# A change to a kernel

A Trainium2 kernel in Tile for eight cores. Each change is traced through the code before it is run; then its result is given, and at the end why.

## The inputs

From the reference program:

~~~python
D_MODEL = 1024
BATCH = 1
SEQ = 512
DEPTH = 1
CHUNK = 64
POOL_WINDOWS = (2, 4, 8, 16)
POOL_GROUPS = len(POOL_WINDOWS)
D_POOL = D_MODEL // 2
POOL_GC = D_POOL // POOL_GROUPS
RWKV_HEAD = 64
D_RWKV = D_MODEL
RWKV_HEADS = D_RWKV // RWKV_HEAD
D_DECAY_LORA = 64
D_AAA_LORA = 64
D_GATE_LORA = 160
D_FF = 4 * D_MODEL
N_BRANCH = 2
D_SHIFTED = 3 * D_RWKV + D_DECAY_LORA + D_AAA_LORA + D_GATE_LORA
D_IN = D_POOL + D_SHIFTED + N_BRANCH * D_MODEL
SHIFT_SPLITS = (D_RWKV, 2 * D_RWKV, 3 * D_RWKV, 3 * D_RWKV + D_DECAY_LORA,
                3 * D_RWKV + D_DECAY_LORA + D_AAA_LORA)
ALPHA = (2 * DEPTH) ** 0.25
BETA = (8 * DEPTH) ** -0.25
LN_EPS = 1e-5
GN_EPS = 64e-5
kernel_name = "hybrid_pool_rwkv7_adaln_deepnorm"
_drawn_inputs = setup_float32
def setup_float32(seed: int = 0) -> dict:
    key = jax.random.key(0)
    ks = jax.random.split(key, 28)
    L = DEPTH
    def nrm(k, shape, scale):
        return jax.random.normal(k, shape, jnp.float32) * scale
    return {
        "x": nrm(ks[0], (BATCH, SEQ, D_MODEL), 1.0),
        "c": nrm(ks[1], (BATCH, D_MODEL), 1.0),
        "w_ada": nrm(ks[2], (L, D_MODEL, 6 * D_MODEL), 0.5 * D_MODEL ** -0.5),
        "b_ada": nrm(ks[3], (L, 6 * D_MODEL), 0.02),
        "w_in": nrm(ks[4], (L, D_MODEL, D_IN), D_MODEL ** -0.5),
        "mu_shift": jax.random.uniform(ks[5], (L, D_SHIFTED), jnp.float32),
        "pool_mix": nrm(ks[6], (L, POOL_GROUPS, POOL_GC, POOL_GC), POOL_GC ** -0.5),
        "pool_scale": 1.0 + nrm(ks[7], (L, D_POOL), 0.1),
        "w_pool_up": nrm(ks[8], (L, D_POOL, D_MODEL), D_POOL ** -0.5),
        "w0": jax.random.uniform(ks[9], (L, D_RWKV), jnp.float32, -4.0, 1.0),
        "w_decay_up": nrm(ks[10], (L, D_DECAY_LORA, D_RWKV), 0.5 * D_DECAY_LORA ** -0.5),
        "a0": nrm(ks[11], (L, D_RWKV), 0.5),
        "w_aaa_up": nrm(ks[12], (L, D_AAA_LORA, D_RWKV), 0.5 * D_AAA_LORA ** -0.5),
        "w_gate_up": nrm(ks[13], (L, D_GATE_LORA, D_RWKV), D_GATE_LORA ** -0.5),
        "k_k": 0.85 + nrm(ks[14], (L, D_RWKV), 0.05),
        "k_a": 1.0 + nrm(ks[15], (L, D_RWKV), 0.05),
        "r_k": nrm(ks[16], (L, RWKV_HEADS, RWKV_HEAD), 0.1),
        "gn_g": 1.0 + nrm(ks[17], (L, D_RWKV), 0.05),
        "gn_b": nrm(ks[18], (L, D_RWKV), 0.02),
        "w_rwkv_up": nrm(ks[19], (L, D_RWKV, D_MODEL), D_RWKV ** -0.5),
        "w_out": nrm(ks[20], (L, D_MODEL, D_MODEL), BETA * D_MODEL ** -0.5),
        "ln1_g": 1.0 + nrm(ks[21], (L, D_MODEL), 0.05),
        "ln1_b": nrm(ks[22], (L, D_MODEL), 0.02),
        "w_ff1": nrm(ks[23], (L, D_MODEL, D_FF), D_MODEL ** -0.5),
        "w_ff2": nrm(ks[24], (L, D_FF, D_MODEL), BETA * D_FF ** -0.5),
        "ln2_g": 1.0 + nrm(ks[25], (L, D_MODEL), 0.05),
        "ln2_b": nrm(ks[26], (L, D_MODEL), 0.02),
    }
def setup_float32(seed=0):
    import zlib
    import numpy as np
    out = dict(_drawn_inputs(seed))
    spreads = {}
    factors = {'w_decay_up': 5.059,
     'k_k': 8.0,
     'k_a': 5.424,
     'gn_g': 7.825,
     'gn_b': 28.394,
     'ln1_b': 2.713,
     'ln2_b': 2.806,
     'pool_scale': 3.348}
    for name, (base, spread) in spreads.items():
        noise = np.random.default_rng([zlib.crc32(name.encode()), seed]).standard_normal(out[name].shape)
        drawn = base * np.exp(spread * noise) if base else spread * noise
        out[name] = __import__('jax').numpy.asarray(drawn.astype(out[name].dtype))
    for name, factor in factors.items():
        out[name] = (out[name] * factor).astype(out[name].dtype)
    return out
def setup_inputs():
    return {k: jnp.asarray(v).astype(jnp.bfloat16) for k, v in setup_float32(0).items()}
~~~

## The kernel

This version passes the check below. Parts that the changes do not touch are left out, as marked.

~~~python
import math
import numpy as np
import concourse.bass as bass
import concourse.tile as tile
from concourse import mybir
from concourse.libnrt import PhysicalAddress, logical_to_physical_core_id
from concourse.kernels.custom_comms.operand import get_peer_info
AF = mybir.ActivationFunctionType
ALU = mybir.AluOpType
BF = mybir.dt.bfloat16
F32 = mybir.dt.float32
AX = ("core_a", "core_b", "hbm")
GROUPS = [list(range(8))]
ALPHA = 2.0 ** 0.25
LN_EPS = 1e-5
GN_EPS = 64e-5
E05 = math.exp(-0.5)
NBIAS = 8
def input_shard_spec():
    return {
        "c": (None, AX),
        "w_ada": (None, AX, None),
        "w0": (None, AX), "a0": (None, AX), "k_k": (None, AX), "k_a": (None, AX),
        "r_k": (None, AX, None), "gn_g": (None, AX), "gn_b": (None, AX),
        "w_decay_up": (None, None, AX), "w_aaa_up": (None, None, AX), "w_gate_up": (None, None, AX),
        "w_ff1": (None, None, AX), "w_ff2": (None, AX, None),
    }
# ... lines 28 to 50 left out
    def __init__(self, t, q):
        self.t, self.q = t, q
    def __getitem__(self, parts):
        return self.t[parts, self.q, :]
class _Ordered:
    def __init__(self, tc, eng):
        self.tc, self.eng, self.on, self.last = tc, eng, False, None
    def __getattr__(self, name):
        f = getattr(self.eng, name)
        def call(*a, **k):
            r = f(*a, **k)
            if self.on and hasattr(r, "ins"):
                if self.last is not None:
                    self.tc.add_manual_dep(r.ins, self.last.ins.name, mybir.DependencyInfo(mybir.DependencyClass.NoSync, mybir.DependencyReason.DATA), reason="issue order")
                self.last = r
            return r
        return call
def kernel(tc, ins, outs):
# ... lines 69 to 86 left out
    SY = nc.sync
    V, S_, T_, P_ = (_Ordered(tc, e) for e in (nc.vector, nc.scalar, nc.tensor, nc.gpsimd))
    def ordered(on):
        for e in (V, S_, T_):
            e.on = on
    from contextlib import ExitStack
    with tc.sbuf_pool(name="keep", bufs=1) as keep, tc.psum_pool(name="ps", bufs=1) as pp:
# ... lines 94 to 96 left out
        def sb(shape, dt=BF, tag=None, bufs=1):
            cnt[0] += 1
            if tag:
                return cur[0].tile(shape, dt, name=f"t{cnt[0]}", tag=tag, bufs=bufs)
            return cur[0].tile(shape, dt, name=f"t{cnt[0]}")
        def kp(shape, dt=BF):
            cnt[0] += 1
            return keep.tile(shape, dt, name=f"k{cnt[0]}")
        def ps(shape, dt=F32):
            cnt[0] += 1
            return pp.tile(shape, dt, name=f"p{cnt[0]}", tag="ps", bufs=8)
        def const(val):
            t = kp([128, 1], F32)
            P_.memset(t[:], val)
            return t
        pid_s = SY.partition_id()
        pid_a = nc.scalar.partition_id()
        def after(d, *gates):
            for g in gates:
                if g is not None:
                    tc.add_manual_dep(d.ins, g.ins.name, mybir.DependencyInfo(mybir.DependencyClass.Sync, mybir.DependencyReason.DATA), reason="load order")
            return d
        prb = sb([51, 128])
        P_.memset(prb[:], 0.0)
        P_.dma_start(out=prb[0:48, :], in_=ins["b_ada"][0].rearrange("(a c) -> a c", a=48))
        P_.dma_start(out=prb[48:50, :], in_=ins["mu_shift"][0][3072:3328].rearrange("(a c) -> a c", a=2))
        P_.dma_start(out=prb[50:51, 0:32], in_=ins["mu_shift"][0:1, 3328:3360])
# ... lines 124 to 126 left out
        S_.dma_start(out=wada[:], in_=ins["w_ada"][0][:, 0:2048])
        ident = kp([128, 128])
        S_.dma_start(out=ident[:], in_=t_ident[:, :])
# ... lines 130 to 148 left out
        NCB = 512 + 8 * 64 + 128
# ... lines 150 to 155 left out
        wada2 = [sb([128, 2048]), sb([128, 2048])]
        wru = kp([128, 8, 1024])
        wout = kp([128, 8, 1024])
        wf1 = kp([128, 8, 512])
        wf2 = kp([128, 4, 1024])
        SY.dma_start(out=hm, in_=t_inv[bass.ds(pid_s, 1), :].to_broadcast([128, 1]))
        def loads1(gate):
            def ld(**kw):
                return after(SY.dma_start(**kw), gate)
            ld(out=wlo[:, 5:8, 0:288], in_=lo_src[:, 5:8])
            ld(out=wk, in_=dcols(512 + 1024))
        def loads1b(gate):
            def ld(**kw):
                return after(SY.dma_start(**kw), gate)
            ld(out=wda[0:64, :], in_=ins["w_decay_up"][0])
            ld(out=wda[64:128, :], in_=ins["w_aaa_up"][0])
            ld(out=cb[:, 0:128], in_=t_cb[:, 0:128])
        def loads2(gate):
            hist = [None, None, None]
            def ld(**kw):
                d = after(SY.dma_start(**kw), gate, hist[-3])
                hist.append(d)
            def small(**kw):
                after(SY.dma_start(**kw), gate)
# ... lines 180 to 209 left out
        def gather(dst, src, pattern, rearr=False):
            with tc.collective(replica_groups=GROUPS, shared_outs=[dst], sems=1) as cc:
                (r,) = cc.sems
                if rearr:
                    inc = cc.remote_dma_broadcast_einops(dst, src, remote_sem=r, rearrange=pattern)
                else:
                    inc = cc.remote_dma_broadcast_einops(dst, src, remote_sem=r, repeat=pattern)
                cc.wait_inc(r, inc, acquire=[dst])
# ... lines 218 to 222 left out
        S_.dma_start(out=prow[0:3, :], in_=ins["mu_shift"][0][0:3072].rearrange("(s c) -> s c", s=3)[:, bass.ds(pid_a * 128, 128)])
# ... lines 224 to 227 left out
        V.tensor_tensor(out=cond[:], in0=ch[:], in1=cT[:], op=ALU.mult)
        def modpart(wcol, n):
            p = ps([128, 512])
            for j in range(n):
                T_.matmul(p[:, j:j + 1], lhsT=wcol(j), rhs=cond[:], start=True, stop=True)
            part = sb([128, n], F32)
            loads1(V.tensor_copy(part[:], p[:, 0:n]))
            allp = sb([128, 8, n], F32)
            gather(allp[:], part[:], "R p f -> S p R f")
            return allp
        def modsum(allp, n):
            tot = sb([128, n], F32)
            V.tensor_reduce(out=tot[:], in_=allp[:].rearrange("p r j -> p j r"), axis=mybir.AxisListType.X, op=ALU.add)
            return tot
# ... lines 242 to 244 left out
        BY_ACT = (3, 6, 7)
        BY_DVE = (0, 1, 2, 4, 5)
# ... lines 247 to 265 left out
        V.scalar_tensor_tensor(out=sc1[:], in0=mod1[:, 8:16], scalar=1.0, in1=bada(1), op0=ALU.add, op1=ALU.add)
        sh1 = sb([128, 8], F32)
        V.tensor_tensor(out=sh1[:], in0=mod1[:, 0:8], in1=bada(0), op=ALU.add)
# ... lines 269 to 273 left out
        def own(b, act):
            if act:
                return S_.activation(hmod[:, b, :], pxo(b), AF.Identity, bias=sh1[:, b:b + 1], scale=sc1[:, b:b + 1])
            else:
                V.tensor_scalar(out=hmod[:, b, :], in0=pxo(b), scalar1=sc1[:, b:b + 1], scalar2=sh1[:, b:b + 1], op0=ALU.mult, op1=ALU.add)
# ... lines 279 to 287 left out
        V.tensor_tensor(out=hh[:], in0=pxh[:], in1=bc16(sc1[:]), op=ALU.mult)
        S_.copy(hown[:, :, 16:80], hmod[:])
        V.tensor_tensor(out=hh[:], in0=hh[:], in1=bc16(sh1[:]), op=ALU.add)
        V.tensor_scalar(out=omul[:], in0=pcb[:, 48:51], scalar1=-1.0, scalar2=1.0, op0=ALU.mult, op1=ALU.add)
# ... lines 292 to 294 left out
        def xo_evac():
            S_.activation(xo[:, 0:3], pxoh[0][:, 0:3], AF.Copy, scale=ALPHA)
            S_.activation(xo[:, 4:6], pxoh[0][:, 3:5], AF.Copy, scale=ALPHA)
            S_.activation(xo[:, 3:4], pxoh[1][:, 0:1], AF.Copy, scale=ALPHA)
            S_.activation(xo[:, 6:8], pxoh[1][:, 1:3], AF.Copy, scale=ALPHA)
# ... lines 300 to 320 left out
        V.tensor_scalar(out=omu[:], in0=pc[:, 0:16], scalar1=-1.0, scalar2=1.0, op0=ALU.mult, op1=ALU.add)
        V.tensor_scalar(out=oka[:], in0=col(6), scalar1=-1.0, scalar2=1.0, op0=ALU.mult, op1=ALU.add)
        V.tensor_tensor(out=kk2[:], in0=col(5), in1=col(5), op=ALU.mult)
# ... lines 324 to 330 left out
        HF = (0, 1)
# ... lines 332 to 334 left out
        def proj(w, hf, ks=range(8), p=None):
            p = ps([128, 256]) if p is None else p
            for k in ks:
                T_.matmul(p[:], lhsT=w[:, k, :], rhs=hTh[k // 4][:, hf * 4:hf * 4 + 4, k % 4, :], start=k == 0, stop=k == 7)
            return p
# ... lines 340 to 343 left out
        VEC = lambda n, dt=BF, tag=None: [[half(dt, tag and f"{tag}{i}{f}") for f in HF] for i in range(n)]
# ... lines 345 to 347 left out
        def shift_s(p, t, i, hf):
            S_.activation(t[:, 1 + 256 * hf:257 + 256 * hf], p[:], AF.Copy, scale=col(i))
        def shift_all(p, t, i):
            S_.activation(t[:, 1:513], p[:], AF.Copy, scale=col(i))
        def shift_v(p, t, i, hf, o):
            V.scalar_tensor_tensor(out=fl(o), in0=p, scalar=omu[:, i:i + 1], in1=t[:, hsl(hf)], op0=ALU.mult, op1=ALU.add)
        ksq, kk, km, rinv, rim = VEC(5, tag="sv")
        k0, v0, r0, sa, k2, E3, kkn, at, bn, bt, kt, rt, bp, kq, dP = VEC(15)
# ... lines 356 to 366 left out
        def gates_gen():
            for s in range(2):
                for hf in HF:
# ... lines 370 to 374 left out
                    def ev(p=p, s=s, hf=hf):
                        x = sb([128, 256], F32, tag="gx", bufs=4)
                        V.tensor_scalar(out=x[:], in0=p[:], scalar1=-80.0, scalar2=None, op0=ALU.max)
                        sigq.append(lambda: S_.activation(x[:], x[:], AF.Exp, scale=-1.0))
                        sigq.append(lambda: S_.activation(x[:], x[:], AF.Ln, bias=c_one[:]))
                        sigq.append(lambda: S_.activation(gsd[:, hf * 4:hf * 4 + 4, s, :], x[:].rearrange("p (a b) -> p a b", b=64), AF.Exp, scale=-1.0))
                    yield ev
        gates = gates_gen()
        def sig(n=1):
            for _ in range(n):
                if sigq:
                    sigq.pop(0)()
        def fill_gates(n=1):
            for _ in range(n):
                ev = next(gates, None)
                if ev:
                    ev()
        def prod(hf, n):
            if n == 1:
                V.scalar_tensor_tensor(out=fl(kkn[hf]), in0=fl(rinv[hf]), scalar=1e12, in1=fl(kk[hf]), op0=ALU.min, op1=ALU.mult)
            elif n == 2:
                V.tensor_tensor(out=fl(bn[hf]), in0=fl(kkn[hf]), in1=fl(sa[hf]), op=ALU.mult)
            elif n == 3:
                V.tensor_tensor(out=bt[hf][:], in0=bn[hf][:], in1=E3[hf][:], op=ALU.mult)
            else:
                V.tensor_tensor(out=at[hf][:], in0=kkn[hf][:], in1=E1[hf][:, :, 0:64], op=ALU.mult)
        gs = sb([128, 512])
        def gate(pg, f):
            T_.matmul(pg[:, hsl(f)], lhsT=wg[:, 0, :], rhs=loa12[:, f * 4:f * 4 + 4, 0, :], start=True, stop=False)
            T_.matmul(pg[:, hsl(f)], lhsT=wg[0:32, 1, :], rhs=loa12[0:32, f * 4:f * 4 + 4, 1, :], start=False, stop=True)
# ... lines 405 to 413 left out
        for hf in HF:
            S_.activation(fl(sgz[hf]), pz[hf][:], AF.Sigmoid, bias=col(3))
        for hf in HF:
            S_.activation(fl(sa[hf]), pa[hf][:], AF.Sigmoid, bias=col(4))
            if hf == 0:
                shift_s(pk[1], tA, 1, 1)
        S_.preload_act_table_set("natural_log_exp_and_others")
        pn = [ps([128, 256]) for _ in HF]
        V.tensor_scalar(out=tA[:, 1:257], in0=pk[0][:], scalar1=col(1), scalar2=None, op0=ALU.mult)
# ... lines 423 to 443 left out
        def a_ln(hf):
            S_.activation(lnn[hf][:], pn[hf][:], AF.Ln, bias=c_nb[:], scale=2.0 ** 30)
        def a_rinv(hf):
            S_.activation(fl(rinv[hf]), lnn[hf][:], AF.Exp, bias=c_15[:], scale=-0.5)
        def a_e1(hf):
            return S_.activation(E1[hf][:, :, 1:65], L[hf][:], AF.Exp, scale=-E05)
        def a_e3(hf):
            S_.activation(fl(E3[hf]), fl(L[hf]), AF.Exp, scale=E05)
# ... lines 452 to 483 left out
        filler = fill_gen()
        def fill(n=1):
            for _ in range(n):
                next(filler, None)
        def big(w, nm):
            for h in range(4):
                ld(out=w[:, h * 2:h * 2 + 2], in_=ins[nm][0][h * 256:(h + 1) * 256].rearrange("(k p) c -> p k c", p=128))
        big(wru, "w_rwkv_up")
        big(wout, "w_out")
        HS = (slice(0, 64), slice(64, 128))
        def hps(dt=F32):
            return ps([128, 4, 64], dt)
        def pairs(hf, terms, dt=F32):
            p = hps(dt)
            for c in range(4):
                for h in range(2):
                    for i, (l, r) in enumerate(terms):
                        T_.matmul(p[HS[h], c, :], lhsT=l(h, c), rhs=r(h, c), start=i == 0, stop=i == len(terms) - 1)
            return p
        tm = lambda t: (lambda h, c: t[HS[h], c, :])
        idm = lambda h, c: ident[HS[h], HS[h]]
        def evac(p, eng, rot=True):
            o = sb([128, 4, 64], tag="ev", bufs=16) if rot else half()
            if eng is S_:
                S_.copy(o[:], p[:])
            else:
                V.tensor_copy(o[:], p[:])
            return o
        def trans(hf, src):
            p = hps(BF)
            for c in range(4):
                for h in range(2):
                    T_.transpose(p[HS[h], c, :], src[HS[h], c, :], ident[HS[h], HS[h]])
            return p
        Nn, NT, Gm, P4, ID8 = VEC(5, tag="sv")
        DT, D, E1T, E2T, FT, P2, X1, X2 = VEC(8)
        for f in HF:
            P_.memset(X1[f][:], 0.0)
            P_.memset(X2[f][:], 0.0)
        def vadd(o, p, other):
            V.tensor_tensor(out=o[:], in0=p[:], in1=other, op=ALU.add)
            return o
        def vmask(o, p, m):
            V.tensor_tensor(out=o[:], in0=p[:], in1=bc4(m), op=ALU.mult)
            return o
        def pl_(o, a, b, op=ALU.mult):
            P_.tensor_tensor(out=o[:], in0=a[:], in1=b, op=op)
        pc2 = kp([128, 64], F32)
        col2 = lambda i: pc2[:, i:i + 1]
        def params():
            ptr2 = ps([128, 128], BF)
            T_.transpose(ptr2[:], prow2[:], ident[:])
            S_.copy(pc2[:], ptr2[:, 0:64])
        gg = sb([128, 512])
        bv = [half(), half()]
        bb = [half(), half()]
        rkm = sb([128, 128])
        rk = [half(), half()]
        D2, D2T, D4, D4T, W1, U0, QT, vt, akT, att, akv, btt, ktt, rbT, rkT = ([None, None] for _ in range(15))
        part2 = sb([128, 32], F32)
        allp2 = kp([128, 8, 32], F32)
        def mod_part2():
            p = ps([128, 32])
            for j in range(32):
                T_.matmul(p[:, j:j + 1], lhsT=wada2[j // 16][:, j % 16 * 128:(j % 16 + 1) * 128], rhs=cond[:], start=True, stop=True)
                if j % 8 == 7:
                    if j == 31:
                        S_.copy(part2[:], p[:])
                    yield
        mp2 = mod_part2()
        def rmask(f):
            p = [pairs(f, [(tm(t[f]), tm(rt[f]))]) for t in (bt, kt)]
            def masks(n):
                if n:
                    rkT[f] = vmask(half(), p[1], mUPI)
                else:
                    rbT[f] = vmask(half(), p[0], mUPN)
            return masks
        def qt(f):
            QT[f] = evac(pairs(f, [(idm, tm(rt[f])), (tm(W1[f]), tm(rbT[f]))]), S_, False)
        def bonus(f):
            pb = ps([128, 256])
            T_.matmul(pb[:], lhsT=rkm[:], rhs=fl(rk[f]), start=True, stop=True)
            return lambda: V.tensor_tensor(out=fl(bv[f]), in0=pb[:], in1=fl(v0[f]), op=ALU.mult)
        def bias(f):
            t = half(F32)
            P_.tensor_scalar(out=fl(t), in0=fl(bv[f]), scalar1=col2(9), scalar2=None, op0=ALU.add)
            P_.tensor_tensor(out=fl(bb[f]), in0=fl(t), in1=gs[:, hsl(f)], op=ALU.mult)
        P_.on = True
        wpu = [sb([128, 2, 1024], tag="wp0"), sb([128, 2, 1024], tag="wa")]
        p1 = pairs(0, [(tm(bt[0]), tm(at[0]))])
        p2 = pairs(0, [(tm(at[0]), tm(bt[0]))])
        proj(wr, 1, range(4), pr[:, hsl(1)])
        for n in (1, 2, 4, 3):
            prod(1, n)
        vmask(DT[0], p1, mDT)
        vmask(D[0], p2, mD)
        abS_ = [evac(p1, S_)]
        S_.copy(gs[:], pg[:])
        p1 = pairs(1, [(tm(bt[1]), tm(at[1]))])
        p2 = pairs(1, [(tm(at[1]), tm(bt[1]))])
        vmask(DT[1], p1, mDT)
        abS_.append(evac(p1, S_))
        vmask(D[1], p2, mD)
        PTb = [E1[f][:, :, 64:65].to_broadcast([128, 4, 64]) for f in HF]
        PTn = sb([128, 8, 1])
        for hf in HF:
            S_.activation(PTn[:, hf * 4:hf * 4 + 4, :], E1[hf][:, :, 64:65], AF.Copy, scale=-1.0)
        for f in HF:
            pl_(kt[f], k2[f], E3[f][:])
        for f in HF:
            pl_(FT[f], DT[f], bc4(mID), ALU.add)
        for f in HF:
            pl_(E1T[f], abS_[f], bc4(mE1T))
        for f in HF:
            pl_(bp[f], bt[f], PTn[:, f * 4:f * 4 + 4, :].to_broadcast([128, 4, 64]))
        for f in HF:
            pl_(E2T[f], abS_[f], bc4(mE2T))
        for f in HF:
            pl_(kq[f], kt[f], PTb[f])
        for h in range(2):
            after(P_.dma_start(out=wpu[h][:], in_=ins["w_pool_up"][0][h * 256:(h + 1) * 256].rearrange("(k p) c -> p k c", p=128)), g_e1)
        shift_v(pv[:, hsl(0)], tB, 2, 0, v0[0])
        for f in HF:
            pA = pairs(f, [(tm(DT[f]), tm(D[f]))])
            pB = pairs(f, [(tm(D[f]), tm(DT[f]))])
            D2[f] = evac(pA, V)
            D2T[f] = evac(pB, S_)
        shift_v(pv[:, hsl(1)], tB, 2, 1, v0[1])
        proj(wr, 1, range(4, 8), pr[:, hsl(1)])
        shift_all(pr, tA, 0)
        fill_gates(2)
        for f in HF:
            pA = pairs(f, [(tm(D2T[f]), tm(D2[f]))])
            pB = pairs(f, [(tm(D2[f]), tm(D2T[f]))])
            pC = pairs(f, [(idm, tm(FT[f])), (tm(D2[f]), tm(FT[f]))])
            D4[f] = evac(pA, V)
            D4T[f] = evac(pB, S_)
            S_.copy(P2[f][:], pC[:])
        shift_v(pr[:, hsl(0)], tA, 0, 0, r0[0])
        fill_gates(2)
        for f in HF:
            pA = pairs(f, [(tm(D4T[f]), tm(D4[f]))])
            pB = pairs(f, [(idm, tm(P2[f])), (tm(D4[f]), tm(P2[f]))])
            vadd(ID8[f], pA, bc4(mID))
            S_.copy(P4[f][:], pB[:])
        shift_v(pr[:, hsl(1)], tA, 0, 1, r0[1])
        params()
        fill_gates(2)
        for f in HF:
            pA = pairs(f, [(tm(P4[f]), tm(ID8[f]))])
            pB = pairs(f, [(tm(ID8[f]), tm(P4[f]))])
            V.tensor_copy(Nn[f][:], pA[:])
            S_.copy(NT[f][:], pB[:])
        sig(2)
        for f in HF:
            pl_(rt[f], r0[f], E1[f][:, :, 1:65])
        for f in HF:
            pl_(rk[f], r0[f], k2[f][:])
        P_.tensor_scalar(out=rkm[:], in0=ones_h, scalar1=col2(7), scalar2=None, op0=ALU.mult)
        def cols(t, a):
            return lambda h, c: t[HS[h], c, :].rearrange("p (q b s) -> p q b s", q=2, b=2)[:, :, a, :]
        c4 = lambda t, a: t[:].rearrange("p c (q b s) -> p (c q) b s", q=2, b=2)[:, :, a, :]
        c4p = lambda t: t[:].rearrange("p c (q s) -> p (c q) s", q=2)
        def pairs32(hf, terms):
            p = ps([128, 4, 32])
            for c in range(4):
                for h in range(2):
                    for i, (l, r) in enumerate(terms):
                        T_.matmul(p[HS[h], c, :], lhsT=l(h, c), rhs=r(h, c), start=i == 0, stop=i == len(terms) - 1)
            return p
        for f in HF:
            pA = pairs32(f, [(tm(E1T[f]), cols(Nn[f], 0))])
            V.tensor_copy(c4(X1[f], 0), c4p(pA))
        akp = [pairs(f, [(tm(kt[f]), tm(at[f]))]) for f in HF]
        fill(1)
        akT[0] = vmask(half(), akp[0], mUP)
        for f in HF:
            pA = pairs32(f, [(tm(NT[f]), cols(X1[f], 0))])
            pB = pairs32(f, [(idm, cols(NT[f], 1)), (tm(X1[f]), cols(NT[f], 1))])
            V.tensor_tensor(out=c4(Nn[f], 0), in0=c4p(pA), in1=c4(Nn[f], 0), op=ALU.add)
            S_.copy(c4(NT[f], 1), c4p(pB))
        vtp = [pairs(f, [(tm(v0[f]), lambda h, c: cen[HS[h], HS[h]])]) for f in HF]
        for f in HF:
            vt[f] = evac(vtp[f], S_, False)
        akT[1] = vmask(half(), akp[1], mUP)
        fill_gates(2)
        fill(2)
        sig(2)
        for f in HF:
            pA = pairs32(f, [(tm(E2T[f]), lambda h, c, f=f: Nn[f][HS[h], c, 0:32])])
            V.tensor_copy(X2[f][:, :, 0:32], pA[:])
        pat = [trans(f, at[f]) for f in HF]
        fill(1)
        for f in HF:
            pA = pairs32(f, [(tm(X2[f]), lambda h, c, f=f: NT[f][HS[h], c, 32:64])])
            V.tensor_tensor(out=NT[f][:, :, 32:64], in0=pA[:], in1=NT[f][:, :, 32:64], op=ALU.add)
        for f in HF:
            att[f] = evac(pat[f], V, False)
        for f in HF:
            akv[f] = evac(pairs(f, [(tm(akT[f]), tm(vt[f]))]), S_, False)
        for f in HF:
            P_.tensor_tensor(out=dP[f][:], in0=bc4(mID), in1=PTb[f], op=ALU.mult)
        for f in HF:
            btt[f] = evac(trans(f, bp[f]), S_, False)
        fill_gates(4)
        MT = NT
        for f in HF:
            pA = pairs(f, [(tm(MT[f]), tm(att[f]))])
            pB = pairs(f, [(tm(MT[f]), tm(akv[f]))])
            W1[f] = evac(pA, V, False)
            U0[f] = evac(pB, S_, False)
        for f in HF:
            ktt[f] = evac(trans(f, kq[f]), S_, False)
        V.tensor_scalar(out=gg[:], in0=gs[:], scalar1=col2(8), scalar2=None, op0=ALU.mult)
        sig(3)
        bo = [bonus(f) for f in HF]
        for f in HF:
            bo[f]()
            bias(f)
        fill_gates(4)
        sig(1)
        rm0 = rmask(0)
        of = kp([128, 8, 64])
        oa = kp([128, 8, 64])
        Sst = sb([128, 8, 64])
        Hs = []
        def gh(f):
            pA = pairs(f, [(tm(W1[f]), tm(btt[f]))])
            vadd(Gm[f], pA, dP[f][:])
            p = pairs(f, [(tm(btt[f]), tm(U0[f])), (tm(ktt[f]), tm(vt[f]))])
            Hs.append(half(F32))
            if f == 0:
                S_.copy(Sst[:, 1, :], p[:, 0, :])
            S_.copy(Hs[f][:], p[:])
        def gn_gen(lo, hi):
            n, f = (hi - lo), lo // 4
            q = slice(lo % 4, lo % 4 + n)
            pq_ = po_[lo // 2 - f][:]
            osq, rst, y1, y2 = (sb([128, n, 64])[:] for i in range(4))
            gsl = gg[:].rearrange("p (c t) -> p c t", t=64)[:, lo:hi, :]
            S_.square(osq, pq_)
            V.tensor_tensor(out=y1, in0=pq_, in1=gsl, op=ALU.mult)
            yield
            pvar = hps()[:, 0:n, :]
            T_.matmul(flp(pvar), lhsT=j64, rhs=flp(osq), start=True, stop=True)
            yield
            lnv = sb([128, 256], F32, tag="sh", bufs=3)[:, 0:n * 64]
            S_.activation(lnv, flp(pvar), AF.Ln, bias=c_gneps[:])
            yield
            S_.activation(flp(rst), lnv, AF.Exp, scale=-0.5)
            yield
            V.tensor_tensor(out=y2, in0=y1, in1=rst, op=ALU.mult)
            yield
            V.tensor_tensor(out=of[:, lo:hi, :], in0=y2, in1=bb[f][:, q, :], op=ALU.add)
            yield
        nx = lambda g: next(g, None)
        def step(c):
            e = c - 1
            if e:
                V.tensor_tensor(out=Sst[:, c, :], in0=pch[e % 2][:, e // 2, :], in1=Hs[e // 4][:, e % 4, :], op=ALU.add)
            if c < 7:
                for h in range(2):
                    T_.matmul(pch[c % 2][HS[h], c // 2, :], lhsT=Gm[c // 4][HS[h], c % 4, :], rhs=Sst[HS[h], c, :], start=True, stop=True)
        po = lambda c: _Row(po_[0], c) if c < 4 else _Row(po_[c // 2 - 1], c % 2)
        def out1(c):
            f, q = c // 4, c % 4
            for h in range(2):
                o = po(c)[HS[h]]
                T_.matmul(o, lhsT=U0[f][HS[h], q, :], rhs=rbT[f][HS[h], q, :], start=True, stop=False)
                T_.matmul(o, lhsT=vt[f][HS[h], q, :], rhs=rkT[f][HS[h], q, :], start=False, stop=c == 0)
        def out2(c):
            f, q = c // 4, c % 4
            for h in range(2):
                T_.matmul(po(c)[HS[h]], lhsT=Sst[HS[h], c, :], rhs=QT[f][HS[h], q, :], start=False, stop=True)
        gh(0)
        mid = tc.collective(replica_groups=GROUPS, shared_outs=[allp2[:], gal[:], oa[:]], sems=3)
        mc = mid.__enter__()
        pch = [ps([128, 4, 64]) for _ in range(2)]
        step(1)
        gh(1)
        po_ = [hps(), ps([128, 2, 64]), ps([128, 2, 64])]
        gn = [gn_gen(0, 4), gn_gen(4, 6), gn_gen(6, 8)]
        def warm(n, rhs):
            pw = ps([128, 512])
            for _ in range(n):
                T_.matmul(pw[:], lhsT=ident[:], rhs=rhs, start=True, stop=True)
        def pool_up():
            pyp = ps([128, 8, 64])
            for b in range(8):
                for g in range(4):
                    T_.matmul(pyp[:, b, :], lhsT=wpu[g // 2][:, g % 2, b * 128:(b + 1) * 128], rhs=mp[:, g, :], start=g == 0, stop=g == 3)
                yield pyp
        step(2)
        fill(1)
        rm0(0)
        step(3)
        rm1 = rmask(1)
        sig(12)
        ginc = mc.remote_dma_broadcast_einops(gal[:], gsd[:].rearrange("p a s t -> p a (s t)"), remote_sem=mc.sems[0], rearrange="R p S f -> S p R f")
        rm0(1)
        fill(1)
        step(4)
        qt(0)
        fill(1)
        rm1(0)
        step(5)
        fill(1)
        out1(0)
        out1(1)
        out2(1)
        rm1(1)
        step(6)
        qt(1)
        step(7)
        fill(1)
        for c in (2, 3):
            out1(c)
            out2(c)
        nx(gn[0])
        for c in (4, 5):
            out1(c)
            out2(c)
        nx(gn[1])
        for c in (6, 7):
            out1(c)
            out2(c)
        nx(gn[2])
        for g in (0, 1):
            nx(gn[g])
        fill(1)
        nx(gn[2])
        nx(gn[0])
        nx(gn[1])
        nx(gn[0])
        nx(gn[2])
        nx(gn[1])
        nx(gn[2])
        warm(1, wru[:, 0, 0:512])
        for _ in range(2):
            nx(mp2)
        pmx = hps()
        for g in range(4):
            T_.matmul(pmx[:, g, :], lhsT=pmix[:, g, :], rhs=mm[:, g, :], start=True, stop=True)
        nx(gn[0])
        mp = sb([128, 4, 64])
        V.tensor_tensor(out=mp[:], in0=pmx[:], in1=pc2[:, 13:17].unsqueeze(2).to_broadcast([128, 4, 64]), op=ALU.mult)
        nx(gn[0])
        for g in (1, 2, 1, 2):
            nx(gn[g])
        for _ in range(2):
            nx(mp2)
        warm(1, wru[:, 0, 0:512])
        pup = pool_up()
        for _ in range(8):
            pyp = next(pup)
        warm(2, wru[:, 0, 0:512])
        pinc = mc.remote_dma_broadcast_einops(allp2[:], part2[:], remote_sem=mc.sems[2], repeat="R p f -> S p R f")
        oinc = mc.remote_dma_broadcast_einops(oa[:], of[:], remote_sem=mc.sems[1], rearrange="R p S f -> S p R f")
        g_of = V.last
        for h in range(2):
            after(SY.dma_start(out=wf1[:, h * 4:h * 4 + 4], in_=ins["w_ff1"][0][h * 512:(h + 1) * 512].rearrange("(k p) c -> p k c", p=128)), g_of)
        mc.wait_inc(mc.sems[0], ginc, acquire=[gal[:]])
        mc.wait_inc(mc.sems[1], oinc, acquire=[oa[:]])
        mc.wait_inc(mc.sems[2], pinc, acquire=[allp2[:]])
        mid.__exit__(None, None, None)
        xo_evac()
        yp = kp([128, 8, 64])
        V.tensor_tensor(out=yp[:], in0=pyp[:], in1=sg[:, :, 0, :], op=ALU.mult)
        def scale1(lo, hi):
            for k in range(lo, hi):
                V.tensor_scalar(out=wf1[:, k, :], in0=wf1[:, k, :], scalar1=A2[:, k:k + 1], scalar2=None, op0=ALU.mult)
        stack.close()
        stack = ExitStack()
        cur[0] = stack.enter_context(tc.sbuf_pool(name="phase_b", bufs=1, reuse_waits="tile"))
        hl = lambda: [sb([128, 4, 64]) for _ in HF]
        b4 = lambda i: slice(i * 4, i * 4 + 4)
        parts = [(0, 4), (4, 6), (6, 8)]
        pyr = [ps([128, b - a, 64]) for a, b in parts]
        mi = [None] * 8
        for i, (lo, hi) in enumerate(parts):
            for b in range(lo, hi):
                for r in range(8):
                    T_.matmul(pyr[i][:, b - lo, :], lhsT=wru[:, r, b * 128:(b + 1) * 128], rhs=oa[:, r, :], start=r == 0, stop=r == 7)
            yr, m_ = sb([128, hi - lo, 64]), sb([128, hi - lo, 64])
            g_yr = V.tensor_tensor(out=yr[:], in0=pyr[i][:], in1=sg[:, lo:hi, 1, :], op=ALU.mult)
            V.tensor_tensor(out=m_[:], in0=yr[:], in1=yp[:, lo:hi, :], op=ALU.add)
            for b in range(lo, hi):
                mi[b] = m_[:, b - lo, :]
        for h in range(2):
            after(SY.dma_start(out=wf2[:, h * 2:h * 2 + 2], in_=ins["w_ff2"][0][h * 256:(h + 1) * 256].rearrange("(k p) c -> p k c", p=128)), g_yr)
        for i_, nm in ((0, "ln2_g"), (1, "ln2_b")):
            for h in range(2):
                after(SY.dma_start(out=g2b[h * 64:h * 64 + 64, i_, :], in_=ins[nm][:, h * 512:h * 512 + 512].to_broadcast([64, 512])), g_yr)
        gt1_ = sb([128, 8], F32)
        V.tensor_reduce(out=gt1_[:], in_=allp2[:, :, 0:8].rearrange("p r j -> p j r"), axis=mybir.AxisListType.X, op=ALU.add)
        gt1 = sb([128, 8], F32)
        V.scalar_tensor_tensor(out=gt1[:], in0=gt1_[:], scalar=1.0, in1=pcb[:, 16:24], op0=ALU.add, op1=ALU.add)
        mb2 = kp([128, 24], F32)
        t4, t2 = sb([128, 4, 24], F32), sb([128, 2, 24], F32)
        P_.tensor_tensor(out=t4[:], in0=allp2[:, 0:4, 8:32], in1=allp2[:, 4:8, 8:32], op=ALU.add)
        P_.tensor_tensor(out=t2[:], in0=t4[:, 0:2], in1=t4[:, 2:4], op=ALU.add)
        P_.tensor_tensor(out=mb2[:], in0=t2[:, 0], in1=t2[:, 1], op=ALU.add)
        P_.tensor_tensor(out=mb2[:], in0=mb2[:], in1=pcb[:, 24:48], op=ALU.add)
        P_.tensor_scalar(out=mb2[:, 8:24], in0=mb2[:, 8:24], scalar1=1.0, scalar2=None, op0=ALU.add)
        sh2, sc2, gt2 = (mb2[:, i * 8:i * 8 + 8] for i in range(3))
        A2 = kp([128, 8], F32)
        P_.tensor_tensor(out=A2[:], in0=pc2[:, 17:25], in1=sc2, op=ALU.mult)
        B2 = kp([128, 8], F32)
        P_.tensor_tensor(out=B2[:], in0=pc2[:, 25:33], in1=sc2, op=ALU.mult)
        B2b = kp([128, 8])
        P_.tensor_tensor(out=B2b[:], in0=B2[:], in1=sh2, op=ALU.add)
        ag1 = kp([128, 16], F32)
        P_.tensor_scalar(out=ag1[:], in0=pc2[:, 17:33], scalar1=ALPHA, scalar2=None, op0=ALU.mult)
        pmo = [ps([128, 2, 64]) for _ in range(4)]
        xb, sq, xc = hl(), hl(), hl()
        bcs = lambda a: a.unsqueeze(1).to_broadcast([128, 4, 64])
        bcf = lambda a: a.unsqueeze(2).to_broadcast([128, 4, 64])
        pm, pq = ps([128, 64]), ps([128, 64])
        def mix(b, rs_):
            for r in rs_:
                T_.matmul(pmo[b // 2][:, b % 2, :], lhsT=wout[:, r, b * 128:(b + 1) * 128], rhs=mi[r], start=r == 0, stop=r == 7)
        for rs_ in (range(4), range(4, 6)):
            for b in range(0, 8, 2):
                mix(b, rs_)
        for b in range(0, 8, 2):
            mix(b, (6, 7))
            mix(b + 1, range(8))
        for q in range(4):
            i, h2 = q // 2, slice(q % 2 * 2, q % 2 * 2 + 2)
            for b in (q * 2, q * 2 + 1):
                V.scalar_tensor_tensor(out=xb[i][:, b % 4, :], in0=pmo[q][:, b % 2, :], scalar=gt1[:, b:b + 1], in1=xo[:, b, :], op0=ALU.mult, op1=ALU.add)
            if q == 3:
                V.tensor_tensor(out=sq[i][:, h2, :], in0=xb[i][:, h2, :], in1=xb[i][:, h2, :], op=ALU.mult)
            else:
                S_.square(sq[i][:, h2, :], xb[i][:, h2, :])
            for b in (q * 2, q * 2 + 1):
                T_.matmul(pm[:], lhsT=onesm, rhs=xb[i][:, b % 4, :], start=b == 0, stop=b == 7)
            for b in (q * 2, q * 2 + 1):
                T_.matmul(pq[:], lhsT=onesm, rhs=sq[i][:, b % 4, :], start=b == 0, stop=b == 7)
        pb1 = ps([128, 4])
        for m in range(4):
            for k in range(8):
                T_.matmul(pb1[:, m:m + 1], lhsT=wf1[:, k, m * 128:(m + 1) * 128], rhs=B2b[:, k:k + 1], start=k == 0, stop=k == 7)
        mu = sb([128, 64])
        V.tensor_copy(mu[:], pm[:])
        m2 = sb([128, 64], F32)
        V.tensor_tensor(out=m2[:], in0=pm[:], in1=mu[:], op=ALU.mult)
        var = sb([128, 64], F32)
        V.tensor_tensor(out=var[:], in0=pq[:], in1=m2[:], op=ALU.subtract)
        for i in HF:
            V.tensor_tensor(out=xc[i][:], in0=xb[i][:], in1=bcs(mu[:]), op=ALU.subtract)
        rs = sb([128, 64])
        lv = sb([128, 64], F32)
        S_.activation(lv[:], var[:], AF.Ln, bias=c_lneps[:])
        S_.activation(rs[:], lv[:], AF.Exp, scale=-0.5)
        xn = hl()
        xp = [(0, 1), (1, 4), (4, 8)]
        for a, b in xp:
            i, q = a // 4, slice(a % 4, a % 4 + b - a)
            V.tensor_tensor(out=xn[i][:, q], in0=xc[i][:, q], in1=rs[:].unsqueeze(1).to_broadcast([128, b - a, 64]), op=ALU.mult)
        xa = [sb([128, 8, b - a, 64]) for a, b in xp]
        pieces = [(0, 4), (1, 5), (2, 6), (3,), (7,)]
        fs = [sb([128, 8, len(q), 64]) for q in pieces]
        fr = [sb([128, 8, len(q), 64]) for q in pieces]
        yt = [sb([128, 256]) for _ in HF]
        ya = [sb([128, 8, 256]) for _ in HF]
        tail = tc.collective(replica_groups=GROUPS, shared_outs=[a[:] for a in xa + fr + ya], sems=12)
        tcc = tail.__enter__()
        r3 = lambda t: t[:].rearrange("p a b c -> p a (b c)")
        xinc = [tcc.remote_dma_broadcast_einops(r3(xa[j]), xn[a // 4][:, a % 4:a % 4 + b - a, :].rearrange("p k t -> p (k t)"),
                                                remote_sem=tcc.sems[j], repeat="R p f -> S p R f") for j, (a, b) in enumerate(xp)]
        for j in range(3):
            tcc.wait_inc(tcc.sems[j], xinc[j], acquire=[xa[j][:]])
        warm(8, wru[:, 0, 0:512])
        scale1(0, 8)
        b1 = kp([128, 4], F32)
        V.tensor_copy(b1[:], pb1[:])
        x1 = hl()
        for i in HF:
            xg = sb([128, 4, 64])
            V.tensor_tensor(out=xg[:], in0=xn[i][:], in1=bcf(ag1[:, b4(i)]), op=ALU.mult)
            V.tensor_tensor(out=x1[i][:], in0=xg[:], in1=bcf(ag1[:, 8 + i * 4:12 + i * 4]), op=ALU.add)
        dg = sb([128, 8, 128])
        for b in range(8):
            S_.activation(dg[:, b, :], ident[:], AF.Copy, scale=gt2[:, b:b + 1])
        combf = sb([128, 128], F32)
        S_.copy(combf[:], comb)
        hf1 = sb([128, 4, 512])
        pf1 = [ps([128, 512]) for _ in range(4)]
        for j, (a, b) in enumerate(xp):
            for m in range(4):
                for k in range(a, b):
                    T_.matmul(pf1[m][:], lhsT=wf1[:, k, m * 128:(m + 1) * 128], rhs=xa[j][:, :, k - a, :], start=k == 0, stop=k == 7)
                if j == 2:
                    rl = sb([128, 512])
                    S_.activation(rl[:], pf1[m][:], AF.Relu, bias=b1[:, m:m + 1])
                    V.tensor_tensor(out=hf1[:, m, :], in0=rl[:], in1=rl[:], op=ALU.mult)
        finc = []
        def ff2(p, b, ms, t=slice(0, 512)):
            for m in ms:
                T_.matmul(p[:], lhsT=wf2[:, m, b * 128:(b + 1) * 128], rhs=hf1[:, m, t], start=m == 0, stop=m == 3)
        for j, q in enumerate(pieces):
            if q == (7,):
                pp2 = [ps([128, 256]) for _ in HF]
                for i in HF:
                    ff2(pp2[i], 7, range(4), hsl(i))
                S_.copy(fs[j][:, 0:4, 0, :], pp2[0][:].rearrange("p (a t) -> p a t", t=64))
                V.tensor_copy(fs[j][:, 4:8, 0, :], pp2[1][:].rearrange("p (a t) -> p a t", t=64))
            else:
                pp2 = [ps([128, 512]) for _ in q]
                if j == 0:
                    for i, b in enumerate(q):
                        ff2(pp2[i], b, range(3))
                for i, b in enumerate(q):
                    ff2(pp2[i], b, (3,) if j == 0 else range(4))
                    (S_.copy if i == 0 else V.tensor_copy)(fs[j][:, :, i, :], pp2[i][:].rearrange("p (a t) -> p a t", t=64))
            finc.append(tcc.remote_dma_broadcast_einops(r3(fr[j]), r3(fs[j]), remote_sem=tcc.sems[3 + j], rearrange="R p S f -> S p R f"))
        for j, q in enumerate(pieces):
            tcc.wait_inc(tcc.sems[3 + j], finc[j], acquire=[fr[j][:]])
        pt0, pt1 = ps([128, 384]), ps([128, 128])
        bst = sb([128, 2, 6], F32)
        for j, q in enumerate(pieces):
            for i, b in enumerate(q):
                h, cc_ = b // 4, b % 4
                reg = pt1[HS[h], :] if cc_ == 3 else pt0[HS[h], cc_ * 128:(cc_ + 1) * 128]
                T_.matmul(reg, lhsT=x1[h][:, cc_, :], rhs=ident[:], start=True, stop=False)
                for r in range(8):
                    T_.matmul(reg, lhsT=fr[j][:, r, i, :], rhs=dg[:, b, :], start=False, stop=r == 7)
            if j == 2:
                V.bn_stats(out=bst[:, 0, :], in_=pt0[:])
        V.bn_stats(out=bst[:, 1, :], in_=pt1[:])
        mv = sb([128, 2], F32)
        V.bn_aggr(out=mv[:], in_=bst[:].rearrange("p a b -> p (a b)"))
        V.scalar_tensor_tensor(out=mv[:, 1:2], in0=mv[:, 0:1], scalar=mv[:, 0:1], in1=mv[:, 1:2], op0=ALU.mult, op1=ALU.add)
        pcm = ps([128, 2])
        T_.matmul(pcm[:], lhsT=combf[:], rhs=mv[:], start=True, stop=True)
        nm = sb([128, 2], F32)
        V.tensor_scalar(out=nm[:, 0:1], in0=pcm[:, 0:1], scalar1=-1.0, scalar2=None, op0=ALU.mult)
        V.scalar_tensor_tensor(out=nm[:, 1:2], in0=nm[:, 0:1], scalar=nm[:, 0:1], in1=pcm[:, 1:2], op0=ALU.mult, op1=ALU.subtract)
        lv2 = sb([128, 1], F32)
        S_.activation(lv2[:], nm[:, 1:2], AF.Ln, bias=c_lneps[:], scale=-1.0)
        rs2 = sb([128, 1], F32)
        S_.activation(rs2[:], lv2[:], AF.Exp, scale=-0.5)
        yn, yg = sb([128, 256]), sb([128, 512])
        V.scalar_tensor_tensor(out=yg[:, 384:512], in0=pt1[:], scalar=nm[:, 0:1], in1=g2b[:, 0, 384:512], op0=ALU.add, op1=ALU.mult)
        V.scalar_tensor_tensor(out=yg[:, 256:384], in0=pt0[:, 256:384], scalar=nm[:, 0:1], in1=g2b[:, 0, 256:384], op0=ALU.add, op1=ALU.mult)
        nmr = sb([128, 1], F32)
        V.tensor_tensor(out=nmr[:], in0=nm[:, 0:1], in1=rs2[:], op=ALU.mult)
        S_.activation(yn[:], pt0[:, 0:256], AF.Identity, bias=nmr[:], scale=rs2[:])
        V.scalar_tensor_tensor(out=yt[1][:], in0=yg[:, 256:512], scalar=rs2[:], in1=g2b[:, 1, 256:512], op0=ALU.mult, op1=ALU.add)
        V.tensor_tensor(out=yg[:, 0:256], in0=yn[:], in1=g2b[:, 0, 0:256], op=ALU.mult)
        V.tensor_tensor(out=yt[0][:], in0=yg[:, 0:256], in1=g2b[:, 1, 0:256], op=ALU.add)
        yp_ = [(q, h) for q in (1, 0) for h in HF]
        ov = outs[0][0].rearrange("(r t) (h c) -> h t r c", t=64, h=2)
        for arm in tc.SwitchCoreId([mybir.EngineType.Pool, mybir.EngineType.SP, mybir.EngineType.Activation], n=128):
            rank = arm.logical % 8
            chip = [PhysicalAddress.from_phys(logical_to_physical_core_id(arm.logical - rank + r, arm.node_id_4), node_id=arm.node_id_4) for r in range(8)]
            peer = get_peer_info(arm.pa, chip[0])
            for n, (q, h) in enumerate(yp_):
                tcc.remote_dma(ya[q][HS[h], rank, :], yt[q][HS[h]], remote_sem=tcc.sems[8 + n], pid=peer.peer_pid, routing_id=peer.peer_routing_id, dma_engine_mask=peer.peer_dma_mask)
            if rank == 0:
                for n, (q, h) in enumerate(yp_):
                    tcc.wait_inc(tcc.sems[8 + n], sum(get_peer_info(c, chip[0]).peer_dma_mask.bit_count() for c in chip), acquire=[ya[q][HS[h]]])
                    (SY, nc.scalar)[h].dma_start(out=ov[h][:, :, q * 256:q * 256 + 256], in_=ya[q][HS[h]])
        tail.__exit__(None, None, None)
        stack.close()
~~~

## The check

Each version is built for the chip and then run in the instruction-level simulator with its race detector on. The run must end, and the outputs must be finite and agree with the reference within bounds. A version can fail by a data race, a semaphore race, a deadlock, NaN or inf, wrong values, a read of memory that it has not written, or a refusal by the build. The simulator fills memory that was never written with NaN and refuses most reads of bytes that still belong to an earlier tile. Tile gives a tile its slot at its first write; tiles of one tag take their slots in the order in which the code first writes them, while other ready work may be reordered; a deadlock over slots is found when the kernel is built.

## Change 1, to the kernel above

~~~diff
--- before.py
+++ after.py
@@ -695,15 +695,8 @@
             U0[f] = evac(pB, S_, False)
         for f in HF:
             ktt[f] = evac(trans(f, kq[f]), S_, False)
-        V.tensor_scalar(out=gg[:], in0=gs[:], scalar1=col2(8), scalar2=None, op0=ALU.mult)
         sig(3)
         bo = [bonus(f) for f in HF]
-        for f in HF:
-            bo[f]()
-            bias(f)
-        fill_gates(4)
-        sig(1)
-        rm0 = rmask(0)
         of = kp([128, 8, 64])
         oa = kp([128, 8, 64])
         Sst = sb([128, 8, 64])
@@ -756,6 +749,7 @@
             f, q = c // 4, c % 4
             for h in range(2):
                 T_.matmul(po(c)[HS[h]], lhsT=Sst[HS[h], c, :], rhs=QT[f][HS[h], q, :], start=False, stop=True)
+        bo[0]()
         gh(0)
         mid = tc.collective(replica_groups=GROUPS, shared_outs=[allp2[:], gal[:], oa[:]], sems=3)
         mc = mid.__enter__()
@@ -775,26 +769,31 @@
                     T_.matmul(pyp[:, b, :], lhsT=wpu[g // 2][:, g % 2, b * 128:(b + 1) * 128], rhs=mp[:, g, :], start=g == 0, stop=g == 3)
                 yield pyp
         step(2)
-        fill(1)
+        bo[1]()
+        for f in HF:
+            bias(f)
+        P_.tensor_scalar(out=gg[:], in0=gs[:], scalar1=col2(8), scalar2=None, op0=ALU.mult)
+        fill_gates(2)
+        rm0 = rmask(0)
+        step(3)
         rm0(0)
-        step(3)
+        fill_gates(2)
+        step(4)
         rm1 = rmask(1)
+        qt(0)
         sig(12)
         ginc = mc.remote_dma_broadcast_einops(gal[:], gsd[:].rearrange("p a s t -> p a (s t)"), remote_sem=mc.sems[0], rearrange="R p S f -> S p R f")
-        rm0(1)
-        fill(1)
-        step(4)
-        qt(0)
-        fill(1)
         rm1(0)
         step(5)
-        fill(1)
+        fill(2)
+        rm0(1)
+        step(6)
+        qt(1)
+        fill(2)
+        rm1(1)
         out1(0)
         out1(1)
         out2(1)
-        rm1(1)
-        step(6)
-        qt(1)
         step(7)
         fill(1)
         for c in (2, 3):
@@ -928,9 +927,9 @@
         mu = sb([128, 64])
         V.tensor_copy(mu[:], pm[:])
         m2 = sb([128, 64], F32)
-        V.tensor_tensor(out=m2[:], in0=pm[:], in1=mu[:], op=ALU.mult)
+        V.scalar_tensor_tensor(out=m2[:], in0=pm[:], scalar=-1.0, in1=pm[:], op0=ALU.mult, op1=ALU.mult)
         var = sb([128, 64], F32)
-        V.tensor_tensor(out=var[:], in0=pq[:], in1=m2[:], op=ALU.subtract)
+        V.tensor_tensor(out=var[:], in0=pq[:], in1=m2[:], op=ALU.add)
         for i in HF:
             V.tensor_tensor(out=xc[i][:], in0=xb[i][:], in1=bcs(mu[:]), op=ALU.subtract)
         rs = sb([128, 64])
@@ -955,7 +954,7 @@
                                                 remote_sem=tcc.sems[j], repeat="R p f -> S p R f") for j, (a, b) in enumerate(xp)]
         for j in range(3):
             tcc.wait_inc(tcc.sems[j], xinc[j], acquire=[xa[j][:]])
-        warm(8, wru[:, 0, 0:512])
+        warm(7, wru[:, 0, 0:512])
         scale1(0, 8)
         b1 = kp([128, 4], F32)
         V.tensor_copy(b1[:], pb1[:])
~~~

### Trace

1. Hunks, in the diff's order.
   - Hunk 1: removes the vector write of `gg`, both `bo[f]()`/`bias(f)` calls, `fill_gates(4)`, `sig(1)` and `rm0 = rmask(0)`. It touches `bv`, `bb`, `gg`, tiles of tag `ps` and the list `sigq`.
   - Hunk 2: puts `bo[0]()` before `gh(0)`.
   - Hunk 3: after `step(2)` it puts `bo[1]()`, both `bias(f)`, `gg` on `P_`, `fill_gates(2)` and `rm0 = rmask(0)`. It then reorders `rm0(n)`, `rm1(n)`, `qt`, `step`, `fill` and `out1`/`out2`.
   - Hunk 4: `m2` becomes `-pm*pm` through `scalar_tensor_tensor` with `pm` as both tensor inputs, and `var` uses `add`.
   - Hunk 5: `warm(8)` becomes `warm(7)`.

2. Generator counts. `fill_gates` before: 2+2+2+2+4+4 = 16. After: 2+2+2+2+4+2+2 = 16. `fill` from `step(2)` on, before: six single calls. After: 2+2+1+1 = 6. The bodies of `fill_gen` and part of `gates_gen` are left out, but each is advanced equally often before `pmx` reads `mm`.

3. Does losing `sig(1)` leave work undone before `gsd` is sent? Each of the 4 gates queues 3 lambdas, 12 in all. Calls after the change are 2+2+3+12 = 19 pops, and `sig(12)` comes after the last `fill_gates(2)` and before `ginc`. All entries that the former order had popped by then are popped, so `gsd` is as complete as before.

4. Who writes `bv`, `bb` and `gg` before the first read? `bo[0]()` writes `bv[0]` before `gh(0)`, and `bo[1]()` writes `bv[1]` after `step(2)`. Only then does `bias(f)` read them. The first reader of `gg` is `V.tensor_tensor(out=y1, in0=pq_, in1=gsl, ...)` at `nx(gn[0])`, after `step(7)`. `bb` is read at the last yield of `gn_gen`. Each writer precedes its reader in program order and Tile adds the cross-engine waits.

5. Is `gg` legal on GpSimd? `P_.tensor_scalar(out=gg[:], in0=gs[:], scalar1=col2(8), ...)` reads `gs` from `sb` and `pc2` from `kp`, both SBUF, so the ban on PSUM for that engine is not met. The neighbour `bias` on `P_` already has the same form.

6. Mask order. `masks(0)` makes `rbT[f]` and `masks(1)` makes `rkT[f]`.
   - f = 0: `rm0(0)` is after `step(3)`, `qt(0)` follows `step(4)`, and `rm0(1)` comes before `step(6)`.
   - f = 1: `rm1(0)` comes before `step(5)`, `qt(1)` follows `step(6)`, and `rm1(1)` comes just before `out1(0)`.
   - `out1(0)` needs `rbT[0]` and `rkT[0]`; `out2(1)` needs `QT[0]`; `out1(4)` needs `rkT[1]`. All exist under those names, and a Python `None` is never indexed.
   - `rmask` reads `bt`, `kt` and `rt`, which nothing printed rewrites in between.

7. Can the eight `ps` slots lock?
   - At `gh(1)`: the second `pb`, `pch[1]` and two `gh` tiles are live, which is four.
   - At `rmask(0)`: two `pch`, two mask tiles and perhaps one unfinished gate tile, which is five.
   - At `qt(0)`: two `pch`, `rm0`'s `p[1]`, `rm1`'s two and the `qt` tile, which is six.
   - `xo_evac` reads `pxoh` only after the collective. If those two are PSUM tiles (their allocation is left out), the peak is eight on the printed lines, which still fits.
   - At `fill(2)` after `step(5)`: two `pch` plus one tile of each mask pair, four in all. The former fill after `rm0(1)` also met four.
   - A tile that `fill_gen` might carry across calls cannot be seen. The printed lines show no cycle.

8. `step` order. Steps run 1 to 7 in order, `pch[c % 2]` is written at row `c // 2`, and `Hs[1]` exists since `gh(1)` before `step(2)`. Step 5 first reads `Hs[1]`, at e = 4. The middle trip, c = 4, reads `pch[1][:, 1, :]`, which `step(3)` wrote. This is unchanged.

9. Hunk 4, algebra. `(pm * -1) * pm` gives −µ² and `pq + m2` gives E[x²] − µ². The signs are right, and `mu` is still made for `xc`, so no read loses its writer.

10. Hunk 4, operands. `pm, pq = ps([128, 64]), ps([128, 64])` puts `pm` in PSUM. The new line `V.scalar_tensor_tensor(out=m2[:], in0=pm[:], scalar=-1.0, in1=pm[:], ...)` has `in0` and `in1` both in PSUM. The Trainium skill's page on PSUM states that a VectorE instruction may take at most one tensor input from PSUM; given two, the chip reads the second as zeros and reports no error. The only exemptions are pointer scalars and the match-value pairs. Does either cover `in1`? The scalar is the immediate −1.0 and `in1` is a full [128, 64] tensor, so neither applies. The line it replaces took `in1=mu[:]`, an SBUF copy of the same mean, so it had one PSUM input. The operand set breaks the hardware rule on every schedule.

11. What would follow if it were only executed as the chip does? `m2` would be 0 and `var` would be E[x²]. Over 1024 features µ² is likely a small part of E[x²], so `rs` would shift little and stay finite. A value failure is therefore not the likely form. A refusal of the operand pair when the instruction is built fits better; the skill names no such message, which leaves some doubt.

12. `var` itself: `in0=pq` is PSUM and `in1=m2` is SBUF, one PSUM input, legal. `warm(7)` only drops one matmul into an unread tile; `warm` writes with `start=True, stop=True` and nothing reads `pw`.

13. Weighing. The reordered middle section holds its producers before its readers, and its slot counts stay within eight on the printed lines. The one certain fault is the two-PSUM-input `scalar_tensor_tensor` for `m2`, met at build on any schedule. The forecast is a refusal by the build; the residual chance is that the pair is let through and the small numeric effect goes unnoticed.

Verdict before the run: the build refuses it (chance of passing: 33 in 100).

### Result

The version was refused by the build.

~~~text
AssertionError: scalar_tensor_tensor: in0 and in1 cannot both be in PSUM; an instruction reads at most one non-scalar input from PSUM (copy one to SBUF first)
~~~

## Trying a fix

Step 10 of the trace already found this fault: the message's `in0` and `in1` of `scalar_tensor_tensor` are both `pm[:]` in the new `m2` line, and `pm` comes from `ps`. One of them has to come from SBUF, and `mu`, written two lines earlier, is that copy.

~~~diff
--- before.py
+++ after.py
@@ -928,5 +928,5 @@
         V.tensor_copy(mu[:], pm[:])
         m2 = sb([128, 64], F32)
-        V.scalar_tensor_tensor(out=m2[:], in0=pm[:], scalar=-1.0, in1=pm[:], op0=ALU.mult, op1=ALU.mult)
+        V.scalar_tensor_tensor(out=m2[:], in0=pm[:], scalar=-1.0, in1=mu[:], op0=ALU.mult, op1=ALU.mult)
         var = sb([128, 64], F32)
         V.tensor_tensor(out=var[:], in0=pq[:], in1=m2[:], op=ALU.add)
~~~

The patched line reads `pm` from PSUM and `mu` from SBUF, so the operand rule is met, and `m2` is the negative of the product that passed before; `var` with `add` then gives the former value. The refusal may have hidden a fault in the reordered middle, above all a lock over the eight `ps` slots through the left-out `fill_gen`. The printed slot counts stay within eight, which favours a pass. Chance of passing: 77 in 100.

The patched version passed the check.

The run confirms that the build accepts one PSUM and one SBUF input for `m2`, and that the reordered middle section passes with it; no run tested that section alone, and the patched version was not run on a chip. The patch cures the fault. It gives up squaring the unrounded mean: `m2` again uses the bf16 `mu` and waits for its copy, while the sign flip stays. The printed lines show no other place to mend.

## Why change 1 failed

The deciding rule is the one on the Trainium skill's PSUM page: a VectorE instruction may take at most one tensor input from PSUM. Naming the same tile twice still counts as two inputs. The rule concerns operands, so no order of the other instructions changes it.

Before the change, `V.tensor_copy(mu[:], pm[:])` protected the product: `mu` is an `sb` tile and served as its second input.

On a chip. The build refuses this version, so no program exists and nothing reaches a chip.

The trace in hindsight. Step 10 decided it, by ruling out both exemptions and by naming the SBUF copy `mu` in the replaced line.

Recounted on the printed lines: 16 `fill_gates` advances on each side and, from `step(2)` on, six `fill` advances on each side. After the change the `sig` calls allow 19 pops for 12 queued entries, and six slots are live at `qt(0)`, `pxoh` and any tile of `fill_gen` not counted.

Step 11 guessed that a refusal "fits better" than wrong values; the message settles that. Its estimate that µ² is a small part of E[x²] was not run. Steps 2 and 7 leaned on left-out lines: the bodies of `fill_gen` and `gates_gen`, and the allocation of `pxoh`. The patched version leaves the reordered middle section alone and passes, which settles those doubts for this check. The trace named no second fault, and none appeared.

To carry over. When a VectorE instruction is written or changed, for instance to skip the SBUF copy of a matmul result, check the memory of each tensor input: at most one may be in PSUM, and using the same PSUM tile twice counts as two. Pointer scalars and the inputs of the match-value pairs do not count.
